# A change to a kernel

A Trainium2 kernel in Tile. Each change is traced through the code before it is run; then its result is given, and at the end why.

## The inputs

From the reference program:

~~~python
D_MODEL = 1024
BATCH = 1
SEQ = 512
DEPTH = 2
DEC_BATCH = 1
DEC_SEQ = 512
PAST_LEN = 128
N_MIXERS = 2
N_FGROUPS = 8
F_GROUP = D_MODEL // N_FGROUPS
HEAD_DIM = 128
N_HEADS = D_MODEL // HEAD_DIM
N_KV_HEADS = 2
KV_GROUP = N_HEADS // N_KV_HEADS
QKV_DIM = (N_HEADS + 2 * N_KV_HEADS) * HEAD_DIM
AXIS_DIM = HEAD_DIM // 2
ROPE_THETA = 10000.0
GRID_W = 64
Q_BLOCK = 128
D_FF = 4 * D_MODEL
EPS = 1e-6
kernel_name = "fourier_gqa_axial_hybrid_encoder"
_drawn_inputs = setup_inputs
def setup_inputs(seed: int = 0) -> dict:
    key = jax.random.key(seed)
    ks = jax.random.split(key, 16)
    n_a = (DEPTH + N_MIXERS - 1) // N_MIXERS
    n_b = DEPTH // N_MIXERS
    f32 = jnp.float32
    def w(k, shape, fan_in):
        return jax.random.normal(k, shape, f32) * (fan_in ** -0.5)
    def gain(k, shape):
        return 1.0 + 0.02 * jax.random.normal(k, shape, f32)
    return {
        "x_prompt": jax.random.normal(ks[0], (BATCH, SEQ, D_MODEL), f32),
        "x_sample": jax.random.normal(ks[1], (DEC_BATCH, DEC_SEQ, D_MODEL), f32),
        "fourier_norm": gain(ks[2], (n_a, D_MODEL)),
        "fourier_w_out": w(ks[3], (n_a, D_MODEL, D_MODEL), D_MODEL),
        "attn_norm": gain(ks[4], (n_b, D_MODEL)),
        "attn_w_qkv": w(ks[5], (n_b, D_MODEL, QKV_DIM), D_MODEL),
        "attn_q_norm": gain(ks[6], (n_b, HEAD_DIM)),
        "attn_k_norm": gain(ks[7], (n_b, HEAD_DIM)),
        "attn_w_o": w(ks[8], (n_b, N_HEADS * HEAD_DIM, D_MODEL), N_HEADS * HEAD_DIM),
        "mlp_norm": gain(ks[9], (DEPTH, D_MODEL)),
        "mlp_w_up": w(ks[10], (DEPTH, D_MODEL, D_FF), D_MODEL),
        "mlp_w_down": w(ks[11], (DEPTH, D_FF, D_MODEL), D_FF),
        "final_norm": gain(ks[12], (D_MODEL,)),
    }
def setup_inputs(seed=0):
    import zlib
    import numpy as np
    out = dict(_drawn_inputs(seed))
    spreads = {}
    factors = {'fourier_norm': 4.252,
     'attn_norm': 8.0,
     'attn_q_norm': 8.0,
     'attn_k_norm': 8.0,
     'final_norm': 2.895}
    for name, (base, spread) in spreads.items():
        noise = np.random.default_rng([zlib.crc32(name.encode()), seed]).standard_normal(out[name].shape)
        drawn = base * np.exp(spread * noise) if base else spread * noise
        out[name] = __import__('jax').numpy.asarray(drawn.astype(out[name].dtype))
    for name, factor in factors.items():
        out[name] = (out[name] * factor).astype(out[name].dtype)
    return out
~~~

## The kernel

This version passes the check below. Parts that the changes do not touch are left out, as marked.

~~~python
import math
from contextlib import nullcontext
import numpy as np
import concourse.bass as bass
import concourse.tile as tile
from concourse import mybir
from concourse._compat import with_exitstack
from concourse.masks import make_identity
F32 = mybir.dt.float32
F32R = mybir.dt.float32r
BF16 = mybir.dt.bfloat16
AF = mybir.ActivationFunctionType
ALU = mybir.AluOpType
AX = mybir.AxisListType
P = 128
D = 1024
S = 512
NSEQ = 2
NT = S // P
KC = D // P
DFF = 4096
NF = DFF // P
NH = 8
NKV = 2
HD = 128
EPS = 1e-6
GRID_W = 64
ROPE_THETA = 10000.0
AHEADS = (8, 6)
NPS = (16, 14)
ROW, SUM = ("b11", "b21"), ("b22", "t1", "t2", "t3", "t4")
ROW_GROUPS = ((0, 4), (4, 4), (8, 4), (12, 4)), ((0, 4), (4, 4), (8, 4), (12, 2))
SUM_GROUPS = ((0, 4), (4, 4), (8, 4), (12, 4)), ((0, 2), (2, 4), (6, 4), (10, 4))
@with_exitstack
def trunk_kernel(ctx, tc, x_in, xt_in, y_out, dcos, dsin, feat, rope, gfour, gcol, grow, gfin,
                 w_four, w_nyq, w_qkv, w_o, w_up, w_row2, w_row4, w_sum2, w_sum4, w_down):
    nc = tc.nc
    ctx.enter_context(nc.allow_low_precision(reason="operands split into float32r halves"))
    cons = ctx.enter_context(tc.tile_pool(name="cons", bufs=1))
    rawp = ctx.enter_context(tc.tile_pool(name="rawp", bufs=5))
    wp = ctx.enter_context(tc.tile_pool(name="wp", bufs=4))
# ... lines 42 to 45 left out
    drm = ctx.enter_context(tc.tile_pool(name="drm", bufs=1, space=bass.MemoryType.DRAM))
    n_ = [0]
    def nm(s):
        n_[0] += 1
        return f"{s}_{n_[0]}"
    def slot(shape, dt):
        return act.tile(shape, dt, tag="u4", name=nm("u"))
    def tm(shape=(P, 512), dt=F32):
        return tmp.tile(list(shape), dt, tag="t2", name=nm("t"))
    def small(n=4):
        return sm.tile([P, n], F32, tag="s", name=nm("s"), padded_shape=[P, 8])
    def ps():
        return psp.tile([P, 512], F32, tag="ps", name=nm("ps"))
    def f32(ap):
        return ap.bitcast(F32)
    def mm3(out, lh, ll, rh, rl, first, last):
        nc.tensor.matmul(out, lh, rh, start=first, stop=False)
        nc.tensor.matmul(out, lh, rl, start=False, stop=False)
        nc.tensor.matmul(out, ll, rh, start=False, stop=last)
    def split(dst_hi, dst_lo, src, eng=nc.vector):
        nc.scalar.copy(dst_hi, src)
        eng.tensor_sub(dst_lo, src, f32(dst_hi))
    def split_scaled(dst_hi, dst_lo, src, scale):
        nc.scalar.activation(dst_hi, src, AF.Copy, scale=scale)
        nc.vector.scalar_tensor_tensor(dst_lo, src, scale, f32(dst_hi), ALU.mult, ALU.subtract)
    def load_raw(src, shape=(P, 1024)):
        raw = rawp.tile(list(shape), F32, tag="raw", name=nm("raw"))
        nc.sync.dma_start(raw, src)
        return raw
# ... lines 75 to 82 stand in the diff
        return slot([P, 1024], F32R), slot([P, 1024], F32R)
    def load_w(src, eng=nc.vector, parts=1, home=own):
        raw = load_raw(src)
        w = home()
        for i in range(parts):
            sl = slice(i * 1024 // parts, (i + 1) * 1024 // parts)
            split(w[0][:, sl], w[1][:, sl], raw[:, sl], eng)
        return w
    def sumsq(xt, out):
        junk = tm((P, 1024), BF16)
        nc.scalar.activation(junk, xt, AF.Square, accum_out=out)
    def rsqrt(out, ss, n, inv, room=None):
        for step in rsqrt_steps(out, ss, n, inv, room=room):
            step()
    def rsqrt_steps(out, ss, n, inv, more=EPS, room=None):
        v, r = small(n)[:, :n], small(n)[:, :n]
        s, t = (small(n)[:, :n], small(n)[:, :n]) if room is None else (room[:, :n], room[:, n : 2 * n])
        return [
            lambda: nc.vector.tensor_scalar(v, ss, inv, more, ALU.mult, ALU.add),
            lambda: nc.scalar.activation(s, v, AF.Sqrt),
            lambda: nc.vector.reciprocal(r, s),
            lambda: nc.vector.tensor_mul(t, r, r) if room is None else nc.scalar.activation(t, r, AF.Square),
            lambda: nc.vector.tensor_mul(t, t, v),
            lambda: nc.vector.tensor_scalar(t, t, -0.5, 1.5, ALU.mult, ALU.add),
            lambda: nc.vector.tensor_mul(out, t, r),
        ]
    xs, acc = {}, {}
    def load_xs(q, src):
        for i in range(4):
            xs[q, i] = slot([P, 2, 512], F32)
            nc.sync.dma_start(xs[q, i], src[i])
    def xt(q, fo):
        return xs[q, fo // 2][:, fo % 2]
    def square(q, fo, n=512):
        if fo == 0:
            acc[q] = tm()
        s = tm() if fo else acc[q]
# ... lines 120 to 122 left out
    def sums(q, n=NT):
        o = ps()
        for t in range(n):
            nc.tensor.matmul(o[:, 2 * t : 2 * t + 2], acc[q][:, t * P : (t + 1) * P], ones,
                             start=True, stop=True)
        return o[:, 0 : 2 * n : 2], o[:, 64:]
    def spread(r, n=NT):
        o, rows = ps()[:, : n * P], tm()
        for t in range(n):
            nc.tensor.transpose(o[:, t * P : (t + 1) * P], r[:, t : t + 1].broadcast_to([P, P]), ident)
        nc.scalar.copy(rows[:, : n * P], o)
        return rows
# ... lines 135 to 138 left out
    park = drm.tile([NSEQ, 4, P, 2, 512], F32, name="park")
    def put_away(q, i):
        nc.sync.dma_start(park[q, i], xs[q, i])
    class Blocks:
        def __init__(self, g0):
            self.g0, self.f, self.r, self.rows, self.b = g0, {}, {}, {}, {}
# ... lines 145 to 149 left out
        def root(self, q):
            self.r[q] = small()
            ss, room = sums(q)
            rsqrt(self.r[q][:, :NT], ss, NT, 1.0 / D, room)
        def spread(self, q):
            self.rows[q] = spread(self.r[q])
        def norm(self, q, i):
            f = self.f[q, i]
            nc.vector.tensor_mul(f, f, self.rows[q].unsqueeze(1).broadcast_to([P, 2, 512]))
        def put(self, name, f):
            h = slot([P, 2, 512], F32R), slot([P, 2, 512], F32R)
            split(h[0], h[1], f)
            self.b.setdefault(name, []).append(h)
        def first(self, i):
            self.norm(0, i)
            h = slot([P, 2, 512], F32R), slot([P, 2, 512], F32R)
            nc.scalar.copy(h[0], self.f[0, i])
            self.b.setdefault("b11" if i < 2 else "b21", []).append(h)
        def first_lo(self, i):
            h = self.b["b11" if i < 2 else "b21"][i % 2]
            nc.vector.tensor_sub(h[1], self.f[0, i], f32(h[0]))
        def second(self):
            f, t1, t2 = self.f, [], []
            for c in range(2):
                self.norm(1, c)
                self.put("b12", f[1, c])
                yield
            for c in range(2, 4):
                self.norm(1, c)
                self.put("b22", f[1, c])
                yield
            for c in range(2):
                t1.append(slot([P, 2, 512], F32))
                t2.append(slot([P, 2, 512], F32))
                nc.vector.tensor_sub(t1[c], f[1, c], f[0, c])
                nc.vector.tensor_sub(t2[c], f[1, 2 + c], t1[c])
                self.put("t2", t2[c])
                yield
            for c in range(2):
                nc.vector.tensor_sub(f[1, c], f[1, 2 + c], f[1, c])
                self.put("t3", f[1, c])
                yield
            for c in range(2):
                self.put("t1", t1[c])
            yield
            for c in range(2):
                nc.vector.tensor_sub(f[0, 2 + c], f[0, 2 + c], t2[c])
                self.put("t4", f[0, 2 + c])
                yield
        def second_sums(self):
            f, t1, t2 = self.f, [], []
# ... lines 201 to 230 left out
        raw = rawp.tile([P, n], F32, tag="raw", name=nm("raw"))
# ... lines 232 to 284 left out
    class Front:
        def __init__(self, q, c):
            self.q, self.c = q, c
            self.ss, self.r = small(2), small(2)
            self.steps = rsqrt_steps(self.r[:, :2], self.ss[:, :2], 2, 1.0 / D)
            self.xg, self.p, self.m = [None] * 2, [None] * 2, [None] * 2
# ... lines 291 to 331 left out
        def split_odd(self, eng=nc.vector):
# ... lines 333 to 337 left out
        def split(self, eng=nc.vector):
            self.split_even()
            self.split_odd(eng)
# ... lines 341 to 383 left out
        on, ov = ps(), [(ps(), ps()) for _ in range(3)]
# ... lines 385 to 410 left out
    class Fold:
        def __init__(self, j):
            self.j = j
            a = rawp.tile([P, D], F32, tag="raw", name=nm("raw")) if j < 3 else slot([P, D], F32)
            self.a, self.b = w_pair(w_four[:, j], P, a)
# ... lines 416 to 418 left out
        def odd(self):
            hi, lo = lent()
# ... lines 421 to 429 left out
    class FoldNyq:
        def load(self):
            self.a, self.b = w_pair(w_nyq, 72, slot([P, D], F32))
        def combine(self, eng):
            eng.tensor_sub(self.a[0:72], self.a[0:72], self.b[0:72])
        def hi(self):
            self.w = slot([P, 1024], F32R)[0:72]
            nc.scalar.copy(self.w, self.a[0:72])
        def lo(self, eng):
            eng.tensor_sub(self.w[32:64], self.a[32:64], f32(self.w[32:64]))
    def outs(q, fos, ws, c0, n, extra=None):
# ... lines 441 to 474 left out
        nc.gpsimd.dma_start(xs[q, i], xt_in[q][i], accum_op=ALU.add)
    ET = mybir.EngineType
    with tc.manual_schedule(engines={ET.PE, ET.Activation, ET.DVE, ET.Pool, ET.SP}):
# ... lines 478 to 595 left out
        g1.split(gps)
        load_xs(1, xt_in[1])
        blocks = Blocks(0)
# ... lines 599 to 605 left out
        transform(1, hook=hook1)
        raws = [load_raw(w_up[0, 2 * p]) for p in range(4)]
        for fo in range(KC):
            e, = even_outs(1, [fo])
            even_add(1, fo, e)
            if fo < 4:
                for i in range(2 * fo, 2 * fo + 2):
                    blocks.gain(0, i)
                put_away(0, fo)
            if fo == 1:
                blocks.root(0)
            if fo == 2:
                blocks.spread(0)
            if 3 < fo:
                blocks.first(fo - 4)
            if 5 < fo:
                blocks.first_lo(fo - 6)
        rows = []
        def gain1(fo):
            blocks.gain(1, fo)
            if fo % 2:
                put_away(1, fo // 2)
        for fo in range(KC):
# ... lines 629 to 633 left out
            if fo < 2:
                rows.append(halves(raws[fo]))
            if 1 < fo < 4:
                blocks.first_lo(fo)
            if fo == 5:
                rows.append(halves(raws[2]))
        square(1, KC - 1)
        rows.append(halves(raws[3]))
        for fo in range(KC - 2, KC):
            gain1(fo)
    def project(q, fo, ws, parts, n=512):
        o, fs, x = ps(), slice(fo * P, (fo + 1) * P), xt(q, fo)
        for k in range(len(parts)):
            w, a = ws[k], parts[k]
            mm3(o[:, :n], w[0][:, fs], w[1][:, fs], a[0][:, :n], a[1][:, :n], k == 0, k == len(parts) - 1)
        nc.vector.tensor_add(x[:, :n], o[:, :n], x[:, :n])
    spill = [{op: [drm.tile([n, P, 512], F32, name=f"spill_{l}_{op}_{g}") for g, (_, n) in enumerate(groups)]
              for ops, groups in ((ROW, ROW_GROUPS[l]), (SUM, SUM_GROUPS[l])) for op in ops} for l in range(2)]
    plain = [[drm.tile([P, 2, 512], F32, name=f"plain_{l}_{f}") for f in range(NF - 2 * NPS[l])]
             for l in range(2)]
    def product(o, w, h, first=True):
        n = len(h)
        for k in range(n):
            sl = slice(k * P, (k + 1) * P)
            for i, (x, y) in enumerate(((0, 0), (0, 1), (1, 0))):
                nc.tensor.matmul(o, w[x][:, sl], h[k][y], start=first and k + i == 0,
                                 stop=k == n - 1 and i == 2, skip_group_check=not first)
# ... lines 661 to 670 stand in the diff
            nc.scalar.activation(t, t, AF.Square)
        class Pair:
            def __init__(self, p):
                self.p, self.late = p, p >= ah
            def load(self):
                self.raw = load_raw(w_up[l, 2 * self.p])
            def split_row(self):
                self.row = halves(self.raw)
            def first(self):
                self.t = slot([P, 2, 512], F32)
                self.o = ps()
                product(self.o, self.row[0], b("b11"))
                nc.scalar.copy(self.t[:, 0], self.o)
            def second(self):
                product(self.o, self.row[1], b("b21"), False)
                squares(self.t[:, 1], self.o)
            def load_sums(self):
                if self.p < ah:
                    self.load()
                self.r1 = load_raw(w_up[l, 2 * self.p + 1])
            def sums_23(self):
                raw, r1 = self.raw, self.r1
                a11, a21, a22 = raw[:, :512], r1[:, :512], r1[:, 512:]
                self.s = rawp.tile([P, 1024], F32, tag="raw", name=nm("raw"))
                s = self.s
                nc.vector.tensor_sub(s[:, 512:], a11, a21)
                nc.vector.tensor_add(a21, a21, a22)
                nc.vector.tensor_sub(s[:, :512], a21, a11)
            def sum_4(self):
                self.x4 = tm()
                nc.vector.tensor_sub(self.x4, self.raw[:, 512:], self.s[:, :512])
            def split_23(self):
                self.s2, self.s3 = halves(self.s)
            def split_1(self):
                self.s1, self.a22 = halves(self.r1)
            def split_4(self):
                h = slot([P, 2, 512], F32R)
                self.s4 = h[:, 0], h[:, 1]
                split(*self.s4, self.x4)
            def rest(self, nxt, fill=iter(())):
                ob, oc, od = ps(), ps(), ps()
                u2, u3, t = tm(), tm(), self.t
                product(ob, self.s2, b("t2"))
# ... lines 714 to 716 left out
                product(oc, self.s3, b("t3"))
                nc.vector.tensor_add(u3, oc, u2)
                if self.late:
                    self.second()
# ... lines 721 to 727 left out
                product(od, self.s1, b("t1"))
                nc.vector.tensor_add(u3, od, u3)
                squares(u3, u3)
                product(oc, self.a22, b("t4"), False)
                if nxt:
                    nxt.sum_4()
                    nxt.split_1()
                next(fill, None)
                v = tm()
                nc.vector.tensor_add(v, oc, u2)
                squares(v, v)
                next(fill, None)
                if nxt:
                    nxt.split_4()
                product(od, self.s4, b("b22"), False)
# ... lines 743 to 759 stand in the diff
            def load(self):
                self.raw = load_raw(w_up[l, self.f])
            def go(self):
                q, w, o, t = self.q, halves(self.raw), ps(), tm()
                product(o, w[0], b("b11" if q == 0 else "b12"))
                product(o, w[1], b("b21" if q == 0 else "b22"), False)
                squares(t, o)
                nc.scalar.dma_start(plain[l][self.f - 2 * np_][:, q], t)
            def run(self):
                self.load()
                self.go()
        todo = blocks.second() if np_ * 2 < NF else blocks.second_sums()
        pairs = [Pair(p) for p in range(np_)]
        for p in range(ah):
            if 2 * np_ == NF and p == 3:
                blocks.spread(1)
            pair = pairs[p]
            if p < len(rows):
                pair.row = rows[p]
            else:
                pair.load()
                pair.split_row()
            pair.first()
            if p > 0:
                pair.second()
            if p == 1:
                pairs[0].second()
            if p == 2:
                blocks.root(1)
            if 2 * np_ < NF and p == 3:
                blocks.spread(1)
            if p > 3:
                for _ in range(3 - 2 * l):
                    next(todo)
            if 2 * np_ == NF and p == 5:
                pairs[0].load_sums()
                pairs[0].sums_23()
            if 2 * np_ == NF and p == 6:
                pairs[0].split_23()
        if 2 * np_ == NF:
            pairs[0].split_1()
            pairs[0].sum_4()
            for _ in todo:
                pass
            pairs[0].split_4()
        else:
            pairs[0].load_sums()
            next(todo)
            next(todo)
            for f in range(2 * np_, NF):
# ... lines 810 to 812 left out
            pairs[0].sums_23()
            pairs[0].sum_4()
            pairs[0].split_23()
            next(todo)
            next(todo)
            pairs[0].split_1()
            next(todo)
            pairs[0].split_4()
            for _ in todo:
                pass
        pairs[1].load_sums()
        last = [Regular(0, f) for f in range(2 * np_, NF)]
        ahead = ahead(last[1:])
        def early(ahead):
            pairs[-1].first()
            pairs[-1].second()
            pairs[-1].late = False
            for _ in range(3):
                yield next(ahead)
        for p, pair in enumerate(pairs[:-1]):
            if p >= ah:
                pair.first()
            with tc.manual_schedule(engines={ET.DVE}) if p < ah else nullcontext():
                done = pair.rest(pairs[p + 1], early(ahead) if not last and p == np_ - 2 else iter(()))
            if p + 2 < len(pairs):
                if p + 2 >= ah:
                    pairs[p + 2].load()
                pairs[p + 2].load_sums()
            elif last:
# ... lines 842 to 848 stand in the diff
            done = pairs[-1].rest(None, ahead)
# ... lines 850 to 856 stand in the diff
        e, new = [], [True] * 4
        there = set()
        def fetch(op, g, n):
            h = []
            for k in range(0, n, 2):
                hi, lo = slot([P, 2, 512], F32R), slot([P, 2, 512], F32R)
                nc.sync.dma_start(f32(lo), spill[l][op][g][k : k + 2].rearrange("n p f -> p n f"))
                h.append((hi, lo))
            return h
        def put(op, h):
            for hi, lo in h:
                split(hi, lo, f32(lo))
            b[op] = b.get(op, []) + [(hi[:, i], lo[:, i]) for hi, lo in h for i in range(2)]
        def add(x, o):
            nc.vector.tensor_add(x, o, x)
        def add_e(m, o):
            if new[m]:
                nc.scalar.copy(e[m], o)
            else:
                add(e[m], o)
            new[m] = False
        def residual(q, m):
            if (q, m) not in there:
                xs[q, m] = slot([P, 2, 512], F32)
                nc.sync.dma_start(xs[q, m], park[q, m])
                there.add((q, m))
            return xs[q, m]
        early, rows_early, there_later = {}, {}, []
        def row_raw(m, g, n):
            if (0, m, g) in early:
                return early[0, m, g]
            return load_raw(w_row4[4 * l + g, m] if n == 4 else w_row2[m], (P, 2, n * P))
        def sums_raw(m, g, n):
            if (1, m, g) in early:
# ... lines 891 to 935 stand in the diff
        def ahead(regular):
            n = SUM_GROUPS[l][0][1]
            if not regular:
                h = fetch("b11", 0, 4)
                yield
                put("b11", h)
                h = fetch("b21", 0, 4)
# ... lines 943 to 966 stand in the diff
                return
            group(0, 0, ROW_GROUPS[l][0][1], (0, 1))
            regular[0].load()
            yield
            group(0, 0, ROW_GROUPS[l][0][1], (1, 2))
            regular[1].load()
            yield
            group(1, 0, n, (0, 2))
            regular[2].load()
            yield
            group(1, 0, n, (2, 5))
            early[0, 0, 0] = row_raw(0, 0, ROW_GROUPS[l][0][1])
            for q in range(NSEQ):
                residual(q, 0)
# ... lines 981 to 1015 stand in the diff
        ss, room = sums(q)
        rsqrt(r, ss, NT, 1.0 / D, room)
        rs.append(r)
    def late():
        for _ in range(2):
            wkv.append(load_w(w_qkv[2, len(wkv)], home=lent))
    def ready(m):
        for q in range(NSEQ):
            for fo in range(2 * m, 2 * m + 2):
                hT[q].append(make_h(q, fo, KC))
                square(q, fo)
            put_away(q, m)
    second_product(0, blocks, rows, late, ready)
    gb = tm((P, 4, HD))
    nc.sync.dma_start(gb, grow.to_broadcast([P, 4, HD]))
    rraw = rawp.tile([P, 2, NT, HD], F32, tag="raw", name=nm("raw"))
# ... lines 1032 to 1041 left out
    def qkv(cg, q, t, ws, k0=0, k1=KC, o=None):
        o = ps() if o is None else o
        cols = slice(t * P, (t + 1) * P)
        for k in range(k0, k1):
            w = ws[k // 2]
# ... lines 1047 to 1050 left out
    def head_squares(raw, h0, n, ss):
        junk = tm((P, n * HD), BF16)
# ... lines 1053 to 1055 left out
    def norm_rope(raw, nh, table, ts, outs, ss=None, step=None, eng=nc.vector):
        n = nh * len(ts)
        step = nh if step is None else step
        if ss is None:
# ... lines 1060 to 1064 left out
        for h0 in range(0, n, step):
            t = ts[h0 // nh]
            x, t1, t2 = [tm((P, step, HD)) for _ in range(3)]
            for i in range(step):
                nc.scalar.activation(x[:, i], raw[:, (h0 + i) * HD : (h0 + i + 1) * HD],
                                     AF.Copy, scale=r[:, h0 + i : h0 + i + 1])
            def every(ap):
                return ap.unsqueeze(1).broadcast_to([P, step, ap.shape[-1]])
            eng.tensor_mul(t1, x, every(table[:, 0, t]))
            for b in range(2):
                sl, other = slice(b * 64, b * 64 + 64), slice(64 - b * 64, 128 - b * 64)
                nc.vector.tensor_mul(t2[:, :, sl], x[:, :, other], every(table[:, 1, t, sl]))
            for i in range(0, step, 2):
                nc.gpsimd.tensor_add(outs[(h0 + i) // 2].rearrange("p (h d) -> p h d", h=2),
                                     t1[:, i : i + 2], t2[:, i : i + 2])
            yield
    vt, kr, kT, qr, oT = {}, {}, {}, {}, {}
    def transpose_k(q):
        for h in range(NKV):
            pt = ps()
# ... lines 1085 to 1088 left out
            split(kk[:, 0], kk[:, 1], pt)
            kT[q, h] = kk
    def transpose_q(q, h):
        pt = ps()
# ... lines 1093 to 1096 left out
        split(qT[:, 0], qT[:, 1], pt)
        return qT
    def scores(q, h, qT, t):
        kk = kT[q, h // 4]
        s = ps()
        cols = slice(t * P, (t + 1) * P)
# ... lines 1103 to 1105 left out
        p = tm()
# ... lines 1107 to 1110 left out
    def transpose_p(probs, sc):
        pt = ps()
        for t in range(NT):
            nc.tensor.transpose(pt[:, t * P : (t + 1) * P], probs[t][:, sc * P : (sc + 1) * P], ident)
        k = slot([P, 2, 512], F32R)
        split(k[:, 0], k[:, 1], pt)
        return k
    def values(q, h, pts):
        o = ps()
        c = (h // 4) * HD
        for sc in range(NT):
            vh, vl = vt[q][0][:, sc, c : c + HD], vt[q][1][:, sc, c : c + HD]
            mm3(o, vh, vl, pts[sc][:, 0], pts[sc][:, 1], sc == 0, sc == NT - 1)
        t = slot([P, 2, 512], F32R)
        split(t[:, 0], t[:, 1], o)
        oT[q, h] = t
    transposes = {(2, 1, 2): 0, (0, 0, 3): 1}
# ... lines 1128 to 1134 stand in the diff
                kr[q] = slot([P, NT, 256], F32)
            else:
                for i in range(2):
                    qr[q, 2 * cg + i] = slot([P, NT, 256], F32)
            for t in range(NT if (cg, q) != (1, 1) else 2):
                if (cg, q, t) in transposes:
                    transpose_k(transposes[cg, q, t])
                if (cg, q, t) == (1, 1, 1):
                    first = transpose_q(0, 0)
                if (cg, q) == (2, 0):
                    o = qkv(cg, q, t, ws, KC - 2, KC, begun[t])
                else:
                    o = qkv(cg, q, t, ws)
                if (cg, q, t) == (2, 0, 0):
                    token_scale(1)
                r = rs[q][:, t : t + 1]
                if cg == 2:
                    raw = tm((P, 256))
# ... lines 1153 to 1155 left out
                else:
                    raw = tm()
                    nc.scalar.activation(raw, o, AF.Copy, scale=r)
                    todo = norm_rope(raw, 4, rt["q"], [t], [qr[q, 2 * cg + i][:, t] for i in range(2)])
                for _ in todo:
                    pass
    heads = [(q, h) for q in range(NSEQ) for h in range(NH)]
    raw, ss = slot([P, 1024], F32), small(8)
    o = qkv(1, 1, 2, ws)
    probs = [scores(*heads[0], first, t) for t in range(NT)]
# ... lines 1166 to 1168 left out
    o = qkv(1, 1, 3, ws)
# ... lines 1170 to 1172 left out
    ahead = []
    for n in range(1, len(heads) + 1):
        pts, nxt = [], []
        for t in range(NT):
            if n < len(heads):
                nxt.append(scores(*heads[n], qT, t))
            pts.append(transpose_p(probs, t))
            if n > 2 and t == 0:
                next(todo, None)
        last = nxt[-1] if nxt else last
# ... lines 1183 to 1188 left out
        if n in (6, 8, 10, 12):
            ahead.append(load_w(w_o[len(ahead)], nc.vector, 2))
    blocks = Blocks(2 * KC)
    nc.scalar.activation(one[:, :1], last[:, :1], AF.Sqrt)
    for kh in range(2):
        ahead += [load_w(w_o[k], home=lent) for k in range(len(ahead), 4 * kh + 4)]
        ws = ahead[4 * kh :]
        for q in range(NSEQ):
            if kh == 0:
                load_xs(q, park[q])
            for fo in range(KC):
                project(q, fo, ws, [(oT[q, 4 * kh + k][:, 0], oT[q, 4 * kh + k][:, 1]) for k in range(4)])
# ... lines 1201 to 1203 left out
                blocks.gain(q, fo)
                if fo % 2:
                    put_away(q, fo // 2)
                if (q, fo) == (1, 1):
                    blocks.root(0)
                if (q, fo) == (1, 3):
                    blocks.spread(0)
                if (q, fo) > (1, 3):
                    blocks.first(fo - 4)
                if (q, fo) > (1, 4):
                    blocks.first_lo(fo - 5)
    blocks.first_lo(3)
    second_product(1, blocks, ())
    ats = []
    for f in range(NF - 2 * NPS[1]):
        raw = load_raw(plain[1][f], (P, 2, 512))
        hi, lo = slot([P, 2, 512], F32R), slot([P, 2, 512], F32R)
        split(hi, lo, raw)
        ats.append([(hi[:, q], lo[:, q]) for q in range(NSEQ)])
    ws = [load_w(w_down[f]) for f in range(NF - 2 * NPS[1])]
    gf = rawp.tile([P, D], F32, tag="raw", name="gf")
    nc.sync.dma_start(gf, gfin.to_broadcast([P, D]))
    class Out:
        def __init__(self, parts=1):
            self.ss, self.r = small(parts), small(1)[:, 0:1]
        def square(self, x, i=0):
            junk = tm((P, x.shape[-1]), BF16)
# ... lines 1231 to 1239 left out
    class OutT:
        def __init__(self, q, n):
            self.q, self.n, self.r, self.y = q, n, small(n), []
# ... lines 1243 to 1263 left out
    with tc.manual_schedule(engines={ET.PE, ET.Activation, ET.DVE, ET.Pool, ET.SP}):
# ... lines 1265 to 1302 left out
        for step in root[4:]:
# ... lines 1304 to 1323 left out
        for step in root[:2]:
            step()
        nc.vector.tensor_mul(y[:, sl], x[:, sl], gf[:, sl])
        for step in root[2:]:
# ... lines 1328 to 1339 left out
def _constants():
# ... lines 1341 to 1356 left out
    c2, s2 = np.cos(a2), np.sin(a2)
# ... lines 1358 to 1370 left out
    row = np.repeat(np.arange(S // GRID_W, dtype=f), GRID_W)
# ... lines 1372 to 1378 left out
def kernel(**inputs):
# ... lines 1380 to 1386 left out
    def rows(x):
        return x.reshape(S, D)[TOK][:, FEA]
    def pairs(x):
# ... lines 1390 to 1394 left out
    halves = np.arange(HD).reshape(2, 2, 32).swapaxes(0, 1).reshape(HD)
# ... lines 1396 to 1447 left out
~~~

## The check

Each version is built for the chip and then run in the instruction-level simulator with its race detector on. The run must end, and the outputs must be finite and agree with the reference within bounds. A version can fail by a data race, a semaphore race, a deadlock, NaN or inf, wrong values, a read of memory that it has not written, or a refusal by the build. The simulator fills memory that was never written with NaN and refuses most reads of bytes that still belong to an earlier tile. Tile gives a tile its slot at its first write; tiles of one tag take their slots in the order in which the code first writes them, while other ready work may be reordered; a deadlock over slots is found when the kernel is built.

## Change 1, to the kernel above

~~~diff
--- before.py
+++ after.py
@@ -75,8 +75,11 @@
     def own():
         w = wp.tile([P, 2, 1024], F32R, tag="w", name=nm("w"))
         return w[:, 0], w[:, 1]
-    def halves(raw, n=512):
-        hi, lo = own()
+    def narrow():
+        w = slot([P, 2, 512], F32R)
+        return w[:, 0], w[:, 1]
+    def halves(raw, n=512, home=own):
+        hi, lo = home()
         split(hi[:, : 2 * n], lo[:, : 2 * n], raw)
         return [(hi[:, i * n : (i + 1) * n], lo[:, i * n : (i + 1) * n]) for i in range(2)]
     def lent():
@@ -661,10 +664,10 @@
     def first_product(l, blocks, rows, ahead):
         def b(name):
             return [(h[0][:, i], h[1][:, i]) for h in blocks.b[name] for i in range(2)]
-        def put(op, p, src):
+        def put(op, p, src, queue):
             for g, (p0, n) in enumerate(ROW_GROUPS[l] if op in ROW else SUM_GROUPS[l]):
                 if p0 <= p < p0 + n:
-                    (nc.scalar if op in ("b11", "b21", "b22") else nc.sync).dma_start(spill[l][op][g][p - p0], src)
+                    (nc.scalar if op in ("b11", "b21", "b22") else queue).dma_start(spill[l][op][g][p - p0], src)
         np_, ah = NPS[l], AHEADS[l]
         def squares(t, src):
             nc.scalar.activation(t, src, AF.Relu)
@@ -743,17 +746,17 @@
                 nc.vector.tensor_add(t[:, 0], od, u2)
                 squares(t[:, 0], t[:, 0])
                 return t[:, 1], t[:, 0], v, u3
-            def out(self, b11, b12, b21, b22):
+            def out(self, b11, b12, b21, b22, eng=nc.gpsimd, queue=nc.sync):
                 p = self.p
                 t = slot([P, 2, 512], F32)
                 t4 = tm()
-                nc.gpsimd.tensor_sub(t[:, 0], b12, b11)
-                nc.gpsimd.tensor_sub(t[:, 1], b22, t[:, 0])
-                nc.gpsimd.tensor_sub(b12, b22, b12)
-                nc.gpsimd.tensor_sub(t4, b21, t[:, 1])
+                eng.tensor_sub(t[:, 0], b12, b11)
+                eng.tensor_sub(t[:, 1], b22, t[:, 0])
+                eng.tensor_sub(b12, b22, b12)
+                eng.tensor_sub(t4, b21, t[:, 1])
                 for op, x in (("b11", b11), ("b21", b21), ("b22", b22), ("t1", t[:, 0]), ("t2", t[:, 1]),
                               ("t3", b12), ("t4", t4)):
-                    put(op, p, x)
+                    put(op, p, x, queue)
         class Regular:
             def __init__(self, q, f):
                 self.q, self.f = q, f
@@ -842,7 +845,7 @@
                 last[0].load()
             if not last and p == np_ - 3:
                 next(ahead)
-            pair.out(*done)
+            pair.out(*done, queue=nc.sync if last or p < np_ - 2 else nc.gpsimd)
         if last:
             pairs[-1].first()
         with tc.manual_schedule(engines={ET.DVE, ET.SP} | (set() if last else {ET.PE})):
@@ -850,7 +853,7 @@
         with tc.manual_schedule(engines={ET.SP}):
             for _ in ahead:
                 pass
-            pairs[-1].out(*done)
+            pairs[-1].out(*done, nc.vector)
         for r in last:
             r.go()
     def second_product(l, blocks, rows, late=lambda: None, ready=lambda m: None):
@@ -891,45 +894,66 @@
                 return early[1, m, g]
             w = w_sum4[3 * l + g, m] if n == 4 else w_sum2[m]
             return [load_raw(w[:, i : i + 2], (P, 2, n * P)) for i in (0, 2)]
-        def row(m, g, n, b):
-            x0 = residual(0, m)
-            a11, a12 = rows_early.pop(m, None) or halves(row_raw(m, g, n), n * P)
-            o = ps()
-            product(o, a11, b["b11"])
-            add_e(m, o)
-            product(o, a12, b["b21"], False)
-            add(x0[:, 0], o)
-        def sums(m, g, n, b):
-            x0, x1 = residual(0, m), residual(1, m)
-            x, y = sums_raw(m, g, n)
-            a12, a21, a11, a22 = x[:, 0], x[:, 1], y[:, 0], y[:, 1]
-            s = rawp.tile([P, 2, n * P], F32, tag="raw", name=nm("raw"))
-            nc.vector.tensor_add(s[:, 1], a21, a22)
-            nc.vector.tensor_sub(s[:, 0], s[:, 1], a11)
-            nc.gpsimd.tensor_sub(a11, a11, a21)
-            nc.gpsimd.tensor_sub(a12, a12, s[:, 0])
-            s2, s1 = halves(s, n * P)
-            s3, a22 = halves(y, n * P)
-            hi, lo = own()
-            s4 = hi[:, : n * P], lo[:, : n * P]
-            split(*s4, a12)
-            o6, o5, o7 = ps(), ps(), ps()
-            product(o6, s2, b["t2"])
-            add_e(m, o6)
-            product(o5, s1, b["t1"])
-            add(x1[:, 1], o5)
-            product(o7, s3, b["t3"])
-            add(x1[:, 1], o7)
-            product(o5, s4, b["b22"], False)
-            add(x1[:, 0], o5)
-            product(o7, a22, b["t4"], False)
-            add(x0[:, 1], o7)
-        steps = [(4 * p0 + m * n if l or i else 16 * g - 8 + 4 * m if g else m - 4, i, m, g, n)
+        class Row:
+            def __init__(self, m, g, n):
+                self.m, self.g, self.n = m, g, n
+            def load(self):
+                residual(0, self.m)
+                self.raw = None if self.m in rows_early else row_raw(self.m, self.g, self.n)
+            def split(self):
+                self.w = rows_early.pop(self.m, None) or halves(self.raw, self.n * P, (own, narrow)[self.n == 2])
+            def first(self):
+                self.o = ps()
+                assert held["b11"] == self.g
+                product(self.o, self.w[0], b["b11"])
+                add_e(self.m, self.o)
+            def second(self):
+                assert held["b21"] == self.g
+                product(self.o, self.w[1], b["b21"], False)
+                add(xs[0, self.m][:, 0], self.o)
+        class Sums:
+            def __init__(self, m, g, n):
+                self.m, self.g, self.n, self.o = m, g, n, {}
+            def load(self):
+                for q in range(NSEQ):
+                    residual(q, self.m)
+                self.x, self.y = sums_raw(self.m, self.g, self.n)
+            def sum_123(self):
+                a21, a11, a22 = self.x[:, 1], self.y[:, 0], self.y[:, 1]
+                s = self.s = rawp.tile([P, 2, self.n * P], F32, tag="raw", name=nm("raw"))
+                nc.vector.tensor_add(s[:, 1], a21, a22)
+                nc.vector.tensor_sub(s[:, 0], s[:, 1], a11)
+                nc.vector.tensor_sub(a11, a11, a21)
+            def split_12(self):
+                self.s2, self.s1 = halves(self.s, self.n * P, (own, narrow)[self.n == 2])
+            def sum_4(self):
+                nc.vector.tensor_sub(self.x[:, 0], self.x[:, 0], self.s[:, 0])
+            def split_4(self):
+                hi, lo = (own, narrow)[self.n == 2]()
+                self.s4 = hi[:, : self.n * P], lo[:, : self.n * P]
+                split(*self.s4, self.x[:, 0])
+            def split_3(self):
+                self.s3, self.a22 = halves(self.y, self.n * P, (own, narrow)[self.n == 2])
+            def go(self, i):
+                m, x0, x1 = self.m, xs[0, self.m], xs[1, self.m]
+                op, name, bank, dst = ((("s1", "t1", 5, x1[:, 1])), ("s3", "t3", 7, x1[:, 1]), ("s2", "t2", 6, None),
+                                       ("s4", "b22", 5, x1[:, 0]), ("a22", "t4", 7, x0[:, 1]))[i]
+                assert held[name] == self.g
+                first = bank not in self.o
+                if first:
+                    self.o[bank] = ps()
+                product(self.o[bank], getattr(self, op), b[name], first)
+                if dst is None:
+                    add_e(m, self.o[bank])
+                else:
+                    add(dst, self.o[bank])
+        steps = [(4 * p0 + (m * n if i or n == 4 else 4 * (m // 2)) if l or i else 16 * g - 8 + 4 * m if g else m - 4, i, m, g, n)
                  for i, groups in enumerate((ROW_GROUPS[l], SUM_GROUPS[l]))
                  for g, (p0, n) in enumerate(groups) for m in range(4)]
+        held = dict.fromkeys(ROW + SUM, 0)
         b, left = {}, [len(steps) // 4] * 4
         def group(i, g, n, ops=(0, 5)):
-            ops = (("b11", "b21"), ("t2", "t1", "t3", "b22", "t4"))[i][slice(*ops)]
+            ops = (("b11", "b21"), ("t1", "t3", "t2", "b22", "t4"))[i][slice(*ops)]
             for op in ops:
                 b.pop(op, None)
                 put(op, fetch(op, g, n))
@@ -943,24 +967,24 @@
                 raws = [row_raw(0, 0, 4)]
                 yield
                 raws.append(row_raw(1, 0, 4))
-                h2 = fetch("t2", 0, n)
+                h1 = fetch("t1", 0, n)
                 yield
                 residual(0, 0)
-                h1 = fetch("t1", 0, n)
+                h3 = fetch("t3", 0, n)
                 yield
                 put("b21", h)
                 rows_early[0] = halves(raws[0], 4 * P)
                 yield
-                put("t2", h2)
+                put("t1", h1)
                 rows_early[1] = halves(raws[1], 4 * P)
                 yield
                 for m in range(2, 4):
                     early[0, m, 0] = row_raw(m, 0, 4)
                     residual(0, m - 1)
-                there_later.append(("t1", h1))
-                for op in ("t3", "b22", "t4"):
+                there_later.append(("t3", h3))
+                for op in ("t2", "b22", "t4"):
                     there_later.append((op, fetch(op, 0, n)))
-                    if op == "t3":
+                    if op == "t2":
                         residual(0, 3)
                         early[1, 0, 0] = sums_raw(0, 0, n)
                 residual(1, 0)
@@ -981,35 +1005,105 @@
             early[1, 0, 0] = sums_raw(0, 0, n)
             for q in range(NSEQ):
                 residual(q, 1)
-        def two_rows(m0):
-            o, w = [ps(), ps()], []
-            with tc.manual_schedule(engines={ET.PE}):
-                for i in range(2):
-                    m = m0 + i
-                    w.append(rows_early.pop(m, None) or halves(row_raw(m, 0, 4), 4 * P))
-                    product(o[i], w[i][0], b["b11"])
-                    add_e(m, o[i])
-                for i in range(2):
-                    product(o[i], w[i][1], b["b21"], False)
-                    add(residual(0, m0 + i)[:, 0], o[i])
-                    put(*there_later[2 * (m0 > 0) + i])
-        first_product(l, blocks, rows, ahead)
-        e += [tm() for _ in range(4)]
-        for k, (_, i, m, g, n) in enumerate(sorted(steps)):
-            if i and g == len(SUM_GROUPS[l]) - 1 and m > 1:
-                late()
-            if m == 0 and g > 0:
-                group(i, g, n)
-            if there_later and i + g == 0:
-                if m % 2 == 0:
-                    two_rows(m)
-            else:
-                (row, sums)[i](m, g, n, b)
+        def finish(m):
             left[m] -= 1
             if left[m] == 0:
                 nc.vector.tensor_add(xs[0, m][:, 1], xs[0, m][:, 1], e[m])
                 nc.vector.tensor_add(xs[1, m], xs[1, m], e[m].unsqueeze(1).broadcast_to([P, 2, 512]))
                 ready(m)
+        first_product(l, blocks, rows, ahead)
+        e += [tm() for _ in range(4)]
+        items, waiting = [], []
+        for _, i, m, g, n in sorted(steps):
+            if i:
+                items.append((waiting, Sums(m, g, n)))
+                waiting = []
+            else:
+                waiting.append(Row(m, g, n))
+        assert not waiting
+        later = [[2, op, 0, h] for op, h in there_later[1:]]
+        def change(op, i, g):
+            if g + 1 < len((ROW_GROUPS, SUM_GROUPS)[i][l]):
+                later.append([0, op, g + 1, fetch(op, g + 1, (ROW_GROUPS, SUM_GROUPS)[i][l][g + 1][1])])
+        if there_later:
+            rows, sums = items[0]
+            items[0] = [], sums
+            with tc.manual_schedule(engines={ET.PE, ET.Activation, ET.DVE}):
+                for r in rows:
+                    r.load()
+                    r.split()
+                sums.load()
+                rows[0].first()
+                rows[1].first()
+                put(*there_later[0])
+                sums.sum_123()
+                sums.sum_4()
+                rows[2].first()
+                rows[3].first()
+                change("b11", 0, 0)
+                for r, step in zip(rows, (sums.split_12, sums.split_4, sums.split_3, lambda: None)):
+                    r.second()
+                    step()
+                change("b21", 0, 0)
+                for r in rows:
+                    finish(r.m)
+        else:
+            rows, sums = items[0]
+            for r in rows:
+                r.load()
+                r.split()
+            sums.load()
+            sums.sum_123()
+            sums.split_12()
+            sums.sum_4()
+            sums.split_4()
+            sums.split_3()
+        def hook():
+            for x in later:
+                x[0] += 1
+            if later and later[0][0] > 2:
+                _, op, g, h = later.pop(0)
+                b.pop(op, None)
+                put(op, h)
+                held[op] = g
+        for k, (rows, sums) in enumerate(items):
+            nrows, nsums = items[k + 1] if k + 1 < len(items) else ([], None)
+            if sums.g == len(SUM_GROUPS[l]) - 1 and sums.m > 1:
+                late()
+            with tc.manual_schedule(engines={ET.PE}):
+                for r in rows:
+                    r.first()
+                    if r.m == 3:
+                        change("b11", 0, r.g)
+                for r in nrows:
+                    r.load()
+                if k:
+                    sums.split_3()
+                hook()
+                for i, op in enumerate(("t1", "t3", "t2", "b22", "t4")):
+                    sums.go(i)
+                    if sums.m == 3:
+                        change(op, 1, sums.g)
+                    if i == 0 and nsums:
+                        nsums.load()
+                    if i == 1:
+                        for r in rows:
+                            r.second()
+                            if r.m == 3:
+                                change("b21", 0, r.g)
+                        hook()
+                        for r in nrows:
+                            r.split()
+                    hook()
+                    if i == 2 and nsums:
+                        nsums.sum_123()
+                        nsums.split_12()
+                    if i == 3 and nsums:
+                        nsums.sum_4()
+                        nsums.split_4()
+            for r in rows:
+                finish(r.m)
+            finish(sums.m)
     hT, rs, wkv = [[], []], [], []
     def token_scale(q):
         r = sm.tile([P, NT], F32, tag="rs", name=nm("rs"), bufs=2)
@@ -1128,7 +1222,7 @@
     begun = [qkv(2, 0, t, wkv, 0, KC - 2) for t in range(NT)]
     token_scale(0)
     for cg in (2, 0, 1):
-        ws = wkv if cg == 2 else [load_w(w_qkv[cg, u], nc.gpsimd, home=own if u < 2 else lent) for u in range(4)]
+        ws = wkv if cg == 2 else [load_w(w_qkv[cg, u], home=own if u < 2 else lent) for u in range(4)]
         for q in range(NSEQ):
             if cg == 2:
                 vt[q] = (slot([P, NT, 256], F32R), slot([P, NT, 256], F32R))
~~~

### Trace

1. The diff, hunk by hunk.
 - `narrow` is a 4 KiB `u4` tile giving two [P,512] halves. `halves` gains `home`.
 - `put`/`out` gain a queue and an engine. Pair np_-2 of layer 0 sends its sums on gpsimd. The last pair uses VectorE for its subtractions.
 - `row`/`sums` become classes `Row`/`Sums` (tags `raw`, `w`, `u4`, `ps`), with `held` as a group guard.
 - The step keys and the op order (`t1,t3,t2,b22,t4`) change.
 - `ahead` fetches t1 and t3 first.
 - A driver with `items`, `later`, `change`, `hook` and `finish` replaces the loop. PE is held in program order.
 - `load_w` of QKV splits on the vector engine.

2. `out`. The four subtractions read and write SBUF tiles only (`t`, `t4`, `b12`), legal on VectorE and GpSimd. `out(*done, nc.vector)` puts the fifth positional argument in `eng`. The gpsimd DMA is fp32 to fp32. Could a fetch pass a spill write on another queue? The skill's DMA page says queues give no order and only the completion semaphore does. The spill is a DRAM pool tile whose reads and writes Tile tracks, so `fetch` waits on the writers.

3. Sort for l=0. Rows of g=0 have keys -4..-1, sums 16g+4m, later rows 16g-8+4m.
 - k0 = rows 0..3 of g0 plus S(g0,m0); k1 = S01; k2 = R10,S02; k3 = R11,S03; k4 = R12,S10; k5 = R13,S11.
 - k12 = R32,S30; k13 = R33,S31; k14 = S32; k15 = S33. That is 16 items, and `assert not waiting` holds.

4. Sort for l=1. Sums have 0,2,4,6 / 8,12,16,20 / 24.. / 40,44,48,52. Rows have 0,4,8,12 / 16.. / 32..44 / 48,48,52,52.
 - k0 = R00,S00; k1 = S01; k2 = R01,S02; k3 = S03; k4 = R02,S10; k5 = R03,S11; k6 = R10,S12.
 - k13 = R23,S31; k14 = R30,R31,S32; k15 = R32,R33,S33. Again 16 items and nothing waiting. The new `4 * (m // 2)` keeps the last rows ahead of S33.

5. Are operands present at k0 of l=0? `ahead` puts b11, b21, t1. `there_later` is t3,t2,b22,t4. t3 is put in the first block; `later` starts t2,b22,t4 at count 2, then b11 and b21 (g1) at 0.
 - The first hook makes t2 3 and puts it. The hook after i=0 puts b22, and the inner one at i=1 puts t4.
 - `go` reads t1,t3 at i=0,1, t2 at i=2, b22 at 3 and t4 at 4: all present.
 - b11 and b21 follow after i=1 (its end hook, count 4) and i=2, long before R10 at k2.
 The slot `there_later[0]` must be t3, and the append order gives that.

6. Does a group change always arrive in time? At S(g,3), k3: t1 is appended at i=0 and counts 1,2,3 over the i=0 hook and two i=1 hooks, so it is put in k3. t3 is put after i=2. t2 counts 1 (i=2), 2 (i=3), 3 (i=4). b22 reaches 3 at k4's first hook and t4 at k4 after i=0. S10 reads them at i=3 and 4. The `held` assertions hold.
 For b11 at k5: appended after `first`, put at i=1's inner hook; b21 is appended at i=1 and put after i=2. R20/R10 come in k6. At l=1 the n=2 group is fetched at k13 and first read at k14. For the last group `g + 1 <` is false.

7. Four `w` slots, in code order. First block, l=0: rows_early 0,1 plus splits of 2,3 fill 4. Each `r.second()` frees one before `split_12`, `split_4`, `split_3`; the end has 3 live. Steady item: row 1, s12, s4, then `split_3` makes 4. The second at i=1 frees the row tile, and the next row's split makes 4. `go(2)` finishes both s1 and s2, then `split_12`; `go(3)` frees s4, then `split_4`; `go(4)` frees s3/a22. Three cross the boundary. The pool is exactly full and every release precedes the next first write in code, so PE's fixed order makes no cycle.

8. Five `raw` slots. First block: rows 2,3, x, y = 4; s is first written after both row splits. Steady: y plus next row, `split_3` frees y, then x', y', the row split, then s': at most 4. With k13's two rows: y+2, then 4 after y is freed. `late` at k14 adds two beside one y. It fits.

9. `u4` slots: the bound is in omitted lines, so only a comparison is possible. The old loop held 7 operands at 4 slots and 8 residuals, 36. Now `fetch` at `change` follows the operand's last product; it takes 2 (lo), later 2 (hi), never above the freed 4. Is `narrow` extra? It is used only where n=2. In l=1 g0 the five sum operands hold 10 instead of 20, and two items' narrow tiles are 6: 8+10+8+6 = 32. In the k3 growth, t1 and t3 add slots while the S03 tiles and old operands leave; below or at 36. At k13 b11/b21 drop to 2 slots each, covering two narrow row tiles. For l=0, `late` and `ready` keep their places relative to the last row use (R33 in k13).

10. PSUM. Row banks 1 or 2 plus o5,o7,o6 is at most 5; the first block has 4. Does o5 mix groups? Each `ps()` is a whole 2 KiB bank. `first = bank not in self.o` starts t1, and b22 continues without start, accumulating on set bits, as the PSUM page describes. DVE's read of o5 between them is tracked by Tile.

11. Algebra. s[:,1]=a21+a22, s[:,0]=that-a11, a11-=a21, x[:,0]-=s[:,0]: `sum_4` runs after `sum_123`, and `split_12` only reads s. `halves(self.s)` gives s2,s1 and `halves(self.y)` gives s3,a22. Destinations: t1 and t3 to x1[:,1], t2 to e, t1+b22 to x1[:,0], t3+t4 to x0[:,1], equal to the old ones. `split_3` of item k at its own start still finds y: next loads take new tiles. Widths: n=2 gives 256 columns and two k chunks.

12. Names. `rows, sums = items[0]` makes `sums` local, but nothing in `second_product` calls the outer `sums`; `token_scale` does so from its own scope. `split(*self.s4, ...)` in a method resolves to the function, not the class. `held` is assigned before any call. `left` is 8 per m, decremented 4 rows + 4 sums, and `finish` runs after the block that did the last adds.

13. QKV splits on VectorE touch the same tiles as GpSimd did; operands are SBUF. Legal.

14. Weighing. No certain fault was met. The riskiest access is `split_12` into a full `w` pool; `self.o` finishing s1 and s2 by `go(2)` before `nsums.split_12()` closes it. The remaining doubt is the unseen `u4` size and `make_h`. The forecast is a pass.

Verdict before the run: it passes the check (chance of passing: 80 in 100).

### Result

The version passed the check.

## Why change 1 passed

A near version deadlocked:

~~~text
DeadlockException: Deadlock detected!
Tile w_2426_14056 (needed by I-14057, InstTensorCopy from kernel.py::66) is waiting for a slot of tag 'w' of pool 'wp' (bufs=4); all of that tag's slots are held by w_2416_13974, w_2417_13977, w_2420_14000, w_2421_14017.
Tile raw_2434_14125 (needed by I-14126, InstTensorTensor from kernel.py::919) is waiting for a slot of tag 'raw' of pool 'rawp' (bufs=5); all of that tag's slots are held by raw_2412_13940, raw_2424_14052, raw_2425_14054, raw_2428_14073, raw_2429_14075.
If the tiles on a line above must be live at the same time, raise bufs= for their tag or give some of them another tag.
  line 1512, in kernel: with _tile.TileContext(nc) as tc:
~~~

From that version to this one (the hunks that bear on the fault; 10 others are left out):

~~~diff
--- before.py
+++ after.py
@@ -76,6 +76,9 @@
         w = wp.tile([P, 2, 1024], F32R, tag="w", name=nm("w"))
         return w[:, 0], w[:, 1]
-    def halves(raw, n=512):
-        hi, lo = own()
+    def narrow():
+        w = slot([P, 2, 512], F32R)
+        return w[:, 0], w[:, 1]
+    def halves(raw, n=512, home=own):
+        hi, lo = home()
         split(hi[:, : 2 * n], lo[:, : 2 * n], raw)
         return [(hi[:, i * n : (i + 1) * n], lo[:, i * n : (i + 1) * n]) for i in range(2)]
@@ -899,10 +902,12 @@
                 self.raw = None if self.m in rows_early else row_raw(self.m, self.g, self.n)
             def split(self):
-                self.w = rows_early.pop(self.m, None) or halves(self.raw, self.n * P)
+                self.w = rows_early.pop(self.m, None) or halves(self.raw, self.n * P, (own, narrow)[self.n == 2])
             def first(self):
                 self.o = ps()
+                assert held["b11"] == self.g
                 product(self.o, self.w[0], b["b11"])
                 add_e(self.m, self.o)
             def second(self):
+                assert held["b21"] == self.g
                 product(self.o, self.w[1], b["b21"], False)
                 add(xs[0, self.m][:, 0], self.o)
~~~

The place that could most easily have broken is item 14 of layer 1, the first with two rows: R30 and R31 with S32. The near version's names fit it when `nm` is counted through the code. There `w_2416` and `w_2417` are the two row splits, `w_2420` is `split_12` and `w_2421` is `split_4`. `w_2426` is `split_3`, a fifth tile in four slots.

In PE order `r.second()` stands after `sums.go(1)`, and `go(1)` reads `s3` from `split_3`. So the row tiles cannot be freed before `w_2426` is written. `raw_2434` is the next item's `s`. It waits because `raw_2412` (`y`) is read by the blocked `split_3`. The other four raws are the loads of R32 and R33 and the next `x` and `y`. The message does not give these roles; they are likely, from the count.

In the passing version these rows have n = 2, so `halves(self.raw, self.n * P, (own, narrow)[self.n == 2])` puts them in `u4`. The `w` pool then peaks at 3 at this point. The slot rule is Tile's (first writes in code order), as the check states it; the message shows only which tiles wait and which hold the slots.

On a chip. No chip run of this version is shown, and a pass in the simulator leaves that open.

The trace in hindsight. Step 7 decided the forecast but closed the risk only for one row per item: "Steady item: row 1, s12, s4, then `split_3` makes 4". Item 14 has two rows, which would make 5 without `narrow`; with it the pool holds 3. So "The pool is exactly full" and "Three cross the boundary" are false there: 3 and 2. Step 14 repeats this by naming `split_12`; `split_3` was the tight write.

Step 9's "never above the freed 4" is false where layer 1 goes from n = 2 to n = 4: 2 slots are freed and 4 taken. Step 9 treats `narrow` only as a cost in `u4` and rests on a left-out pool size; the pass settles that doubt.

To carry over. When a software-pipelined loop gets an item with more rows than usual, count the pool's slots at that item. Check whether the instruction that frees a tile stands, in the fixed engine order, behind one that needs the new tile.
